# A change to a kernel

A Trainium2 kernel in raw Bass. Each change is traced through the code before it is run; then its result is given, and at the end why.

## The inputs

From the reference program:

~~~python
D_MODEL = 2048
BATCH = 1
SEQ = 256
DEPTH = 1
FOX_HEADS = 8
FOX_HEAD_DIM = 128
FOX_BLOCK = 128
GDN_HEADS = 8
GDN_HEAD_DIM = 128
GDN_CONV = 4
GDN_CHUNK = 64
MLSTM_HEADS = 8
MLSTM_QK_DIM = 64
MLSTM_V_DIM = 128
MLSTM_CHUNK = 64
D_FF = 5632
FFN_CONV = 3
N_BRANCH = 3
EPS = 1e-6
FOX_W = FOX_HEADS * FOX_HEAD_DIM
GDN_W = GDN_HEADS * GDN_HEAD_DIM
MLSTM_QK_W = MLSTM_HEADS * MLSTM_QK_DIM
MLSTM_V_W = MLSTM_HEADS * MLSTM_V_DIM
IN_SPLITS = (
    ("fox_q", FOX_W), ("fox_k", FOX_W), ("fox_v", FOX_W), ("fox_f", FOX_HEADS),
    ("gdn_qkv", 3 * GDN_W), ("gdn_z", GDN_W), ("gdn_b", GDN_HEADS), ("gdn_a", GDN_HEADS),
    ("ml_q", MLSTM_QK_W), ("ml_k", MLSTM_QK_W), ("ml_v", MLSTM_V_W),
    ("ml_i", MLSTM_HEADS), ("ml_f", MLSTM_HEADS), ("ml_o", MLSTM_V_W),
    ("gate", N_BRANCH * D_MODEL),
)
D_IN = sum(w for _, w in IN_SPLITS)
kernel_name = "hybrid_fox_gdn_mlstm_convffn"
_drawn_inputs = setup_inputs
def setup_inputs(seed: int = 0) -> dict:
    key = jax.random.key(seed)
    ks = jax.random.split(key, 24)
    f32 = jnp.float32
    resid = (2 * DEPTH) ** -0.5
    def nrm(k, shape, scale):
        return jax.random.normal(k, shape, f32) * scale
    dt = jnp.exp(jax.random.uniform(ks[6], (DEPTH, GDN_HEADS), f32, np.log(1e-3), np.log(1e-1)))
    return {
        "x": nrm(ks[0], (BATCH, SEQ, D_MODEL), 1.0),
        "norm_mix_g": 1.0 + nrm(ks[1], (DEPTH, D_MODEL), 0.02),
        "w_in": nrm(ks[2], (DEPTH, D_MODEL, D_IN), D_MODEL ** -0.5),
        "fox_f_bias": 3.0 + nrm(ks[3], (DEPTH, FOX_HEADS), 0.5),
        "gdn_conv_w": nrm(ks[4], (DEPTH, GDN_CONV, 3 * GDN_W), GDN_CONV ** -0.5),
        "gdn_a_log": jnp.log(jax.random.uniform(ks[5], (DEPTH, GDN_HEADS), f32, 1.0, 16.0)),
        "gdn_dt_bias": dt + jnp.log(-jnp.expm1(-dt)),
        "gdn_norm_g": 1.0 + nrm(ks[7], (DEPTH, GDN_HEAD_DIM), 0.02),
        "ml_i_bias": nrm(ks[8], (DEPTH, MLSTM_HEADS), 0.1),
        "ml_f_bias": jax.random.uniform(ks[9], (DEPTH, MLSTM_HEADS), f32, 3.0, 6.0),
        "ml_norm_g": 1.0 + nrm(ks[10], (DEPTH, MLSTM_V_DIM), 0.02),
        "gate_bias": nrm(ks[11], (DEPTH, N_BRANCH * D_MODEL), 0.01),
        "w_fox_proj": nrm(ks[12], (DEPTH, FOX_W, D_MODEL), FOX_W ** -0.5),
        "w_gdn_proj": nrm(ks[13], (DEPTH, GDN_W, D_MODEL), GDN_W ** -0.5),
        "w_ml_proj": nrm(ks[14], (DEPTH, MLSTM_V_W, D_MODEL), MLSTM_V_W ** -0.5),
        "w_out": nrm(ks[15], (DEPTH, D_MODEL, D_MODEL), D_MODEL ** -0.5 * resid),
        "norm_ffn_g": 1.0 + nrm(ks[16], (DEPTH, D_MODEL), 0.02),
        "w_up": nrm(ks[17], (DEPTH, D_MODEL, 2 * D_FF), D_MODEL ** -0.5),
        "ffn_conv_w": nrm(ks[18], (DEPTH, FFN_CONV, 2 * D_FF), FFN_CONV ** -0.5),
        "w_down": nrm(ks[19], (DEPTH, D_FF, D_MODEL), D_FF ** -0.5 * resid),
        "norm_final_g": 1.0 + nrm(ks[20], (D_MODEL,), 0.02),
    }
def setup_inputs(seed=0):
    import zlib
    import numpy as np
    out = dict(_drawn_inputs(seed))
    spreads = {}
    factors = {'gdn_norm_g': 28.934,
     'ml_i_bias': 64.0,
     'ml_norm_g': 36.689,
     'gate_bias': 8.0,
     'norm_ffn_g': 5.637,
     'norm_final_g': 23.796,
     'fox_f_bias': 26.544,
     'w_fox_proj': 2.902}
    for name, (base, spread) in spreads.items():
        noise = np.random.default_rng([zlib.crc32(name.encode()), seed]).standard_normal(out[name].shape)
        drawn = base * np.exp(spread * noise) if base else spread * noise
        out[name] = __import__('jax').numpy.asarray(drawn.astype(out[name].dtype))
    for name, factor in factors.items():
        out[name] = (out[name] * factor).astype(out[name].dtype)
    return out
~~~

## The kernel

This version passes the check below. Parts that the changes do not touch are left out, as marked.

~~~python
from contextlib import ExitStack
import concourse.bass as bass
from concourse import mybir
ALU = mybir.AluOpType
ACT = mybir.ActivationFunctionType
AX = mybir.AxisListType
F32 = mybir.dt.float32
F32R = mybir.dt.float32r
P = 128
SEQ = 256
D = 2048
KT = D // P
NT = SEQ // P
H = 8
HD = 128
L = 64
NC = SEQ // L
FF = 5632
FKT = FF // P
GROUPS = D // 256
EPS = 1e-6
NEG = -1e30
FOX_Q, FOX_K, FOX_V, FOX_F = 0, 1024, 2048, 3072
GDN_QKV, GDN_Z, GDN_B = 3080, 6152, 7176
ML_Q, ML_V, ML_I, ML_O, GATE = 7192, 8216, 9240, 9256, 10280
SLOTS = 4
CHUNK = 1024
UNIT = 4096
UNITS = [("gdn", GDN_QKV, 0), ("small", 0, 0)]
# ... lines 30 to 38 left out
UNIT_CHUNKS = {"small": 1, "gdn": 4, "foxqk": 4, "mlqk": 4, "foxv": 8, "mlv": 8, "z": 8, "mlo": 8, "gate": 4, "proj": 2}
CHUNKS = [(u, t) for u, (kind, _, _) in enumerate(UNITS) for t in range(UNIT_CHUNKS[kind])]
N1 = len(CHUNKS)
SMALL = 4
assert UNITS[CHUNKS[SMALL][0]][0] == "small"
def last_chunk(kind, g):
    return max(c for c, (u, _) in enumerate(CHUNKS) if UNITS[u][0] == kind and UNITS[u][2] == g)
# ... lines 46 to 49 left out
MIXED = ((2, 6), (6, 10), (10, 14), (14, 16))
RING = 3
DOWN_ROUNDS = (FKT // 2 - 1) // RING
assert DOWN_ROUNDS * RING == FKT // 2 - 1
LEVELS = 6
# ... lines 55 to 66 left out
    for tt in range(NT):
# ... lines 68 to 72 left out
    for lv in range(LEVELS):
# ... lines 74 to 102 left out
    for tt in range(NT):
# ... lines 104 to 111 left out
    for tt in range(NT):
# ... lines 113 to 134 left out
ITEMS, ACT_STEPS, DVE_STEPS = plan_items()
ITEM = {(name, args): k for k, (_, name, args) in enumerate(ITEMS)}
def hybrid_layer_kernel(nc, x, norm_mix_g, w_in, fox_f_bias, gdn_conv_w, gdn_a_log, gdn_dt_bias, gdn_norm_g,
# ... lines 138 to 140 left out
    with ctx:
        cursor = [nc.sbuf_base + (-nc.sbuf_base) % 2048]
        def small(name, shape, dt=F32):
            n = 4
            for s in shape[1:]:
                n *= s
            at = cursor[0]
            cursor[0] += n + (-n) % 64
            return nc.alloc_sbuf_tensor_at(name, shape, dt, offset=at)
# ... lines 150 to 153 left out
        ident = small("ident", [P, P])
# ... lines 155 to 168 left out
        soft_n = small("soft_n", [P, NT, 3, H])
        soft_e = small("soft_e", [P, NT, 3, H])
        neg_a = small("neg_a", [P, H])
        lf = small("lf", [P, NT, H])
        gl = small("gl", [P, NT, 2, H])
        cum = small("cum", [P, NT, 2, H])
        tot = small("tot", [P, NT, 2, H])
        fcum = small("fcum", [P, NT, H])
        beta = small("beta", [P, NT, H])
        rn = small("rn", [P, 2, NT, H])
        eg = small("eg", [P, NT, H])
        c_m = small("c_m", [P, NT, H])
        c_w = small("c_w", [P, NT, H])
        c_k = small("c_k", [P, NT, H])
        e_last = small("e_last", [P, NC, H])
        tiny = small("tiny", [P, NT, H])
        vs = small("vs", [P, NT, H])
        dmax = small("dmax", [P, NT, H])
        inter = small("inter", [P, NT, H])
        m_t = small("m_t", [P, NT, H])
        w_int = small("w_int", [P, NT, H])
        w_int8 = small("w_int8", [P, NT, H])
        e_m = small("e_m", [P, NT, H])
        bm = small("bm", [P, NT, H])
        c_kw = small("c_kw", [P, NT, H])
# ... lines 194 to 208 left out
        def part(name, unit, shape, dt=F32, skip=0):
            n = 4
            for s in shape[1:]:
                n *= s
            assert arena + unit * UNIT + skip + n <= nc.sbuf_usable_end, (name, arena, nc.sbuf_usable_end)
            return nc.alloc_sbuf_tensor_at(name, shape, dt, offset=arena + unit * UNIT + skip)
# ... lines 215 to 225 left out
        xmt = part("xmt", 14, [P, NT, H, L])
        pm_ = part("pm", 16, [P, NT, H, P])
        xp = part("xp", 16, [P, NT, H, L])
        xm = part("xm", 17, [P, NT, H, L])
        ed = part("ed", 18, [P, NT, H, P])
        sq = part("sq", 18, [P, NT, H, HD])
        nlv = part("nlv", 18, [P, NT, H, L])
# ... lines 233 to 278 left out
        ps = ctx.enter_context(nc.psum_tensor("ps", [P, 8, 512], F32))
        def sem(name):
            return ctx.enter_context(nc.semaphore(name))
        def per_slot(name):
            return [sem(f"{name}{s}") for s in range(SLOTS)]
        raw_loaded, hi_ready, lo_ready, chunk_used = (
            per_slot(n) for n in ("raw_loaded", "hi_ready", "lo_ready", "chunk_used"))
        pair_free = [sem(f"pair_free{p}") for p in range(2)]
        item_done = [sem(f"item_done{p}") for p in range(2)]
        item_free = [sem(f"item_free{p}") for p in range(2)]
        names = """ml_zero vs_ready rows_loaded g_loaded g_spread small_loaded x_again gffn_loaded gfin_loaded stored consts rows_turned cols_ready
            sums_ready rstd_ready xs_ready xt_written xt_hi xt_ready
            dve_chain act_chain pool_chain feat_ready feat_turned soft_in soft_exp soft_out beta_exp neg_exp gates_ready
            conv_ready silu_ready sq_ready norm_in norm_root norm_out
            vn_ready
            gam_raw ident_ready xp_ready xt_turned eg_ready e_masked e_exp dk_ready nt_raw nt_strict level_ready x_start kbg_ready
            egq_raw qg_ready coef_in coef_exp coef_ready vb_ready kg_ready st_ready
            mf_raw mf_ready smax_ready p_exp p_ready foxhi_ready
            me_copied me_masked mrow_ready mstat_in mstat_exp mstat_ready mtail_in mtail_exp kw_ready
            mt_raw mt_masked mt_exp mstate_ready
            gsq_in gsq_done groot_in groot_done gy_ready ghi_ready msq_in msq_done mroot_in mroot_done my_ready
            mhi_ready
            gate_in gate_sig y_ready side_hi side_ready side_used
            quarter_done x1_ready xs_pool gate_pre up_tap gate_conv u_conv up_silu h_ready
            """.split()
        S = {n: sem(n) for n in names}
        x_loaded = [sem(f"x_loaded{n}") for n in range(2 * NT)]
        xt_first = [sem(f"xt_first{tt}") for tt in range(NT)]
# ... lines 307 to 309 left out
        def load(sp, c, it, dst, src):
            s = c % SLOTS
            if c >= SLOTS:
                sp.wait_ge(lo_ready[s], c // SLOTS + it)
            sp.dma_start(dst, src).then_inc(raw_loaded[s], 16)
        def split_hi(act, c, it=0):
            s, n = c % SLOTS, (640 if c == SMALL else CHUNK)
            act.wait_ge(raw_loaded[s], 16 * (c // SLOTS + 1) + (32 if s == SMALL % SLOTS and c >= SMALL else 0) + 16 * it)
            if c >= SLOTS:
                act.wait_ge(chunk_used[s], c // SLOTS + it)
            act.activation(w_hi[:, s, 0:n], raw[:, s, 0:n], ACT.Copy).then_inc(hi_ready[s], 1)
        def split_lo(eng, c, it=0):
            s, n = c % SLOTS, (640 if c == SMALL else CHUNK)
            eng.wait_ge(hi_ready[s], c // SLOTS + 1 + it)
            eng.tensor_tensor(w_lo[:, s, 0:n], raw[:, s, 0:n], w_hi[:, s, 0:n],
                              ALU.subtract).then_inc(lo_ready[s], 1)
        def on_pool(c):
            return c % SLOTS == SLOTS - 1
        def chunk_done(eng, c, it=0):
            eng.wait_ge(chunk_used[c % SLOTS], c // SLOTS + 1 + it)
        def item_written(eng, k):
            eng.wait_ge(item_done[k % 2], k // 2 + 1)
        def item_read(eng, name, *args):
            k = ITEM[name, args]
            eng.wait_ge(item_free[k % 2], k // 2 + 1)
        def units_read(eng, kind):
            for u, unit_ in enumerate(UNITS):
                if unit_[0] == kind:
                    eng.wait_ge(pair_free[u % 2], u // 2 + 1)
        def pair(k):
            b = 4 + 2 * (k % 2)
            return ps[:, b:b + 2, :]
        def quarter_written(eng, p, c0, tt, half):
            if tt == 0:
                eng.wait_ge(S["quarter_done"], 2 * p + half + 1)
            else:
                chunk_done(eng, c0 + 2 + half)
        TURNS = ((0, 0), (0, 1), (1, 0), (1, 1), (0, 2), (1, 2), (0, 3), (1, 3))
        def turned(tt, n, lo=0):
            return (xnT[:, 4 * n:4 * n + 4, lo + tt * P:lo + tt * P + P],
                    ps[:, 4 * tt + n, :].rearrange("p (k d) -> p k d", d=P))
        FIRST = ((0, 0), (1, 0), (0, 1), (1, 1))
        def g_bank(b):
            return ps[:, 6 + b if b < 2 else b, :]
        def first_bank(tt, half):
            return {(0, 0): 4, (1, 0): 0, (0, 1): 6, (1, 1): 4}[tt, half]
        def turned_first(tt, half):
            return (xnT[:, 8 * half:8 * half + 8, tt * P:tt * P + P], xnT[:, 8 * half:8 * half + 8, SEQ + tt * P:SEQ + tt * P + P],
                    ps[:, first_bank(tt, half):first_bank(tt, half) + 2, :].rearrange("p b (k d) -> p (b k) d", d=P))
        def heads(ap):
            return ap.rearrange("p a (h d) -> p (a h) d", d=P)
        BLOCKS = (slice(0, L), slice(L, P))
        def within(ap, b):
            return ap[:, b, :].rearrange("p (h l) -> p h l", l=L)
        def over_free(ap, n):
            return ap.unsqueeze(2).to_broadcast([ap.shape[0], ap.shape[1], n])
        def over_heads(ap, n):
            return ap.unsqueeze(1).to_broadcast([ap.shape[0], n, ap.shape[1]])
        def chunk_rows(c):
            return slice(L * (c % 2), L * (c % 2) + L), c // 2
        def query(tt):
            return wq[:, tt, :, 1:3, :].rearrange("p h b l -> p h (b l)")
        def query_pair(h):
            return wq[:, :, h:h + 2, 1:3, :].rearrange("p t h b l -> p h t (b l)")
        gam, bc_ = cum[:, :, 0, :], cum[:, :, 1, :]
        i_pre = pre5[:, :, 3, :]
        @block.sync
# ... lines 377 to 379 left out
            def load_x(tt):
                for half in range(2):
                    cols_ = slice(CHUNK * half, CHUNK * half + CHUNK)
                    sp.dma_start(x_in[:, tt, cols_], xf[:, tt, cols_]).then_inc(x_loaded[2 * tt + half], 16)
# ... lines 384 to 414 left out
            def bias(dst, src):
                sp.dma_start(dst, src.partition_broadcast(P) if src.ndim == 1 else
                             src[0, :].partition_broadcast(P)).then_inc(S["small_loaded"], 16)
# ... lines 418 to 469 left out
        def _(pe):
            def mm(o, l, r, start=True, stop=True):
                return pe.matmul(o, l, r, start=start, stop=stop)
# ... lines 473 to 485 left out
            def three(o, xh, tt, s, lo, hi, start, stop):
                mm(o, xh[:, tt * P:tt * P + P], w_hi[:, s, lo:hi], start, False)
                mm(o, xh[:, tt * P:tt * P + P], w_lo[:, s, lo:hi], False, False)
                return mm(o, xh[:, SEQ + tt * P:SEQ + tt * P + P], w_hi[:, s, lo:hi], False, stop)
            def high_two(o, xh, tt, s, lo, hi, start):
                mm(o, xh[:, tt * P:tt * P + P], w_hi[:, s, lo:hi], start, False)
                mm(o, xh[:, SEQ + tt * P:SEQ + tt * P + P], w_hi[:, s, lo:hi], False, False)
            def low_one(o, xh, tt, s, lo, hi, stop):
                return mm(o, xh[:, tt * P:tt * P + P], w_lo[:, s, lo:hi], False, stop)
            def tokens(c, kt0, b0):
                s = c % SLOTS
                pe.wait_ge(hi_ready[s], c // SLOTS + 1)
                for t in range(2):
                    for tt in range(NT):
                        high_two(ps[:, b0 + tt, :], xnT[:, kt0 + t, :], tt, s, 512 * t, 512 * t + 512, kt0 + t == 0)
                pe.wait_ge(lo_ready[s], c // SLOTS + 1)
                for t in range(2):
                    for tt in range(NT):
                        last = low_one(ps[:, b0 + tt, :], xnT[:, kt0 + t, :], tt, s, 512 * t, 512 * t + 512, kt0 + t == KT - 1)
                last.then_inc(chunk_used[s], 1)
# ... lines 506 to 534 left out
            def spread(oh, vec):
                for h in range(H):
                    last = pe.transpose(oh[:, h, :], vec[:, h:h + 1].to_broadcast([P, P]), ident[:, :])
                return last
            def item(k):
# ... lines 540 to 571 left out
                    tt, = args
                    t = slice(tt * P, tt * P + P)
                    for h in range(H):
                        last = mm(oh[:, h, :], gk[:, h, t], gk[:, h, t] if name == "kk" else query(tt)[:, h, :])
                elif name == "solve_p":
                    tt, lv = args
                    if lv < LEVELS:
                        pe.wait_ge(S["level_ready"], 2 * lv + tt + 1)
                    if lv == 1:
                        pe.wait_ge(S["x_start"], tt + 1)
                    elif lv:
                        item_read(pe, "solve_x", tt, lv - 1)
                    for h in range(H * (lv > 0)):
                        for r in BLOCKS:
                            last = mm(within(o, 1)[r, h, :], xm[r, tt, h, :], ident[r, r])
                    for h in range(H * (lv < LEVELS)):
                        for r in BLOCKS:
                            last = mm(within(o, 0)[r, h, :], nlv[r, tt, h, :], xm[r, tt, h, :] if lv else ident[r, r])
                elif name == "solve_x":
                    tt, lv = args
                    item_read(pe, "solve_p", tt, lv)
                    for h in range(H):
                        for r in BLOCKS:
                            last = mm(within(o, 0)[r, h, :], xmt[r, tt, h, :], xp[r, tt, h, :])
                elif name == "wt":
                    tt, = args
                    pe.wait_ge(S["kbg_ready"], tt + 1)
                    item_read(pe, "solve_p", tt, LEVELS)
                    for h in range(H):
                        for cb, r in enumerate(BLOCKS):
                            last = mm(within(o, cb)[:, h, :], kbg[r, tt, h, :], xmt[r, tt, h, :])
                elif name == "u":
                    tt, = args
                    pe.wait_ge(S["vb_ready"], tt + 1)
                    item_read(pe, "solve_p", tt, LEVELS)
                    for h in range(H):
# ... lines 608 to 725 left out
            def turn_rows():
                pe.wait_ge(S["rows_loaded"], 16 * 9)
                for n, m in enumerate((82, 96, P, P, 8)):
                    last = pe.transpose(ps[:, 4 + n // 4, (n % 4) * P:(n % 4) * P + m], rows[0:m, n, :], ident[0:m, 0:m])
                last.then_inc(S["rows_turned"], 1)
# ... lines 731 to 734 left out
            def turn_first(n):
                tt, half = FIRST[n]
                pe.wait_ge(S["xs_ready"], (1, 3, 3, 4)[n])
                if n == 3:
                    pe.wait_ge(xt_first[0], 1)
                for t in range(8):
                    kt = 8 * half + t
                    last = pe.transpose(ps[:, first_bank(tt, half) + t // 4, (t % 4) * P:(t % 4) * P + P],
                                        xg[:, tt, kt * P:kt * P + P], ident[:, :])
                last.then_inc(S["xt_written"], 1)
# ... lines 745 to 830 left out
            def ring_round(i, n):
                for j in range(n):
                    if j % 4 == 0:
                        pe.wait_ge(S["side_ready"], i * RING + (7 + j // 4))
                    row_chunk(N4 + 4 + j, i * RING, xnT[:, j // 2, :], False)
# ... lines 836 to 840 left out
        def _(act):
            order = [0]
            def chain(ins):
                order[0] += 1
                ins.then_inc(S["act_chain"], 1)
                act.wait_ge(S["act_chain"], order[0])
            def f(o, i, fn, **kw):
                return act.activation(o, i, fn, **kw)
            def flat(ap):
                return ap.rearrange("p h d -> p (h d)")
            def first_sums(tt, half):
                act.wait_ge(x_loaded[2 * tt + half], 16)
                chain(f(x_sq[:, 0:CHUNK], x_in[:, tt, CHUNK * half:CHUNK * half + CHUNK], ACT.Square,
                        accum_out=ss[:, 0, 2 * tt + half:2 * tt + half + 1]))
                if half == 0:
                    chain(f(start_b[:, tt:tt + 1], ss[:, 0, 2 * tt:2 * tt + 1], ACT.Identity, scale=1.0 / D, bias=eps_c[:, 0:1]))
                else:
                    f(rstd[:, 0, tt:tt + 1], ss[:, 0, 2 * tt + 1:2 * tt + 2], ACT.Sqrt, scale=1.0 / D,
                      bias=start_b[:, tt:tt + 1]).then_inc(S["sums_ready"], 1)
            def first_hi(n):
                act.wait_ge(S["xt_written"], n + 1)
                hi, _, src = turned_first(*FIRST[n])
                f(hi, src, ACT.Copy).then_inc(S["xt_hi"], 1)
            def out_hi(k, half, y, col, ready):
                item_written(act, k)
                o = pair(k).rearrange("p a (h d) -> p (a h) d", d=SEQ)
                f(y[:, 4 * half:4 * half + 4, 0:SEQ], o, ACT.Identity,
                  **({"scale": cols[:, col:col + 1], "bias": 0.0} if col is not None else {"bias": 0.0})).then_inc(S[ready], 1)
            def item(k):
                _, name, args = ITEMS[k]
                o = pair(k)
                free = item_free[k % 2]
                if name == "turn":
                    g, = args
                    item_written(act, k)
                    dst = (sq if g < 4 else gkt if g < 8 else gvt)[:, :, 2 * (g % 4):2 * (g % 4) + 2, :]
                    f(dst.rearrange("p t h d -> p h t d"), o[:, 0, :].rearrange("p (h t d) -> p h t d", h=2, t=2),
                      ACT.Square if g < 4 else ACT.Copy).then_inc(free, 1)
                elif name == "gam":
                    tt, = args
                    act.wait_ge(S["gam_raw"], tt + 1)
                    f(pm_[:, tt, :, :], heads(o), ACT.Exp).then_inc(free, 1)
                    act.wait_ge(S["e_masked"], 2 * tt + 2)
                    f(ed[:, tt, :, :], ed[:, tt, :, :], ACT.Exp).then_inc(S["e_exp"], 1)
                elif name == "solve_p" and args[1] > 0:
                    tt, lv = args
                    item_written(act, k)
                    f(xmt[:, tt, :, :], within(o, 1), ACT.Copy).then_inc(S["xt_turned"] if lv < LEVELS else free, 1)
                elif name == "wt":
                    tt, = args
                    item_written(act, k)
                    f(wq[:, tt, :, 0:4:3, :], o.rearrange("p b (h l) -> p h b l", l=L), ACT.Copy,
                      scale=-1.0).then_inc(free, 1)
                elif name == "u":
                    tt, = args
                    item_written(act, k)
                    f(gvt[:, tt, :, :], heads(o), ACT.Copy).then_inc(free, 1)
                elif name == "ws":
                    c, = args
                    r, tt = chunk_rows(c)
                    other = chunk_rows(c ^ 1)[0]
                    act.wait_ge(S["vn_ready"], c)
                    f(ob[r, tt, :, :], heads(o)[other], ACT.Copy).then_inc(free, 1)
                elif name in ("s0", "s1"):
                    hg, = args
# ... lines 906 to 911 left out
                elif name == "p0":
                    hg, = args
                    item_written(act, k)
                    f(pt0[:, :, hg, :], o.rearrange("p a (h d) -> p (a h) d", d=SEQ), ACT.Copy).then_inc(free, 1)
                elif name == "p1":
                    hg, = args
                    item_written(act, k)
                    f(flat(pt1[:, hg, :, :]), o[:, 0, :], ACT.Copy).then_inc(free, 1)
                elif name == "pv":
                    out_hi(k, args[0], y_fox, None, "foxhi_ready")
                elif name == "mturn":
                    item_written(act, k)
                    f(mkt[:, :, :, :].rearrange("p t h d -> p (t h d)"), o.rearrange("p a b -> p (a b)"), ACT.Copy).then_inc(free, 1)
                elif name == "vbc":
                    tt, = args
                    item_written(act, k)
                    f(me[:, tt, :, :], heads(o), ACT.Copy).then_inc(free, 1)
                elif name == "msel":
                    if args[0] == NC - 1:
# ... lines 931 to 1040 left out
            def mixed_hi(n):
                a, b = MIXED[n]
                f(xnT[:, a:b, 0:SEQ], yT[:, a:b, :], ACT.Copy).then_inc(S["side_hi"], 1)
            def gates_round(i, last=False):
                if last:
                    act.wait_ge(S["y_ready"], GROUPS + 8)
                    f(side[:, :, 0:SEQ], yT[:, 0:2, :], ACT.Copy).then_inc(S["side_hi"], 1)
                c = N1
                for q in range(4):
# ... lines 1050 to 1087 left out
            for n, (tt, b) in enumerate(TURNS):
                act.wait_ge(S["xt_written"], 4 + 4 * tt + b + 1)
                dst, src = turned(tt, b)
                f(dst, src, ACT.Copy).then_inc(S["xt_hi"], 1)
                if n in (2, 3):
                    split_hi(act, N3 + 2 * n - 3)
            def up_round(i, last=False):
                if last:
                    act.wait_ge(S["h_ready"], 1)
                    f(side[:, :, 0:SEQ], hT[:, 0:2, :], ACT.Copy).then_inc(S["side_hi"], 1)
                for v in range(2):
                    for j in range(8):
                        split_hi(act, N3 + 8 * v + j + SLOTS, i * 4)
                        if j == 4:
                            act.wait_ge(S["gate_conv"], i * 2 + (v + 1))
                            f(usil[:, :, :], uacc[:, 0, :, :], ACT.Silu).then_inc(S["up_silu"], 1)
# ... lines 1104 to 1106 left out
            with act.Fori(0, DOWN_ROUNDS) as i:
                for j in range(4 * RING):
                    split_hi(act, N4 + SLOTS + j, i * RING)
                    if j % 4 == 0:
# ... lines 1111 to 1114 left out
                        f(xnT[:, 2 * b:2 * b + 2, 0:SEQ], hT[:, bass.ds(i * (2 * RING) + (2 + 2 * b), 2), :],
                          ACT.Copy).then_inc(S["side_hi"], 1)
            norm_rows(1, lambda: None)
        @block.vector
        def _(dve):
            order = [0]
            def chain(ins):
                order[0] += 1
                ins.then_inc(S["dve_chain"], 1)
                dve.wait_ge(S["dve_chain"], order[0])
            tt_ = dve.tensor_tensor
            def first_scale(tt, half):
                if half == 0:
                    dve.wait_ge(S["sums_ready"], tt + 1)
                    chain(dve.reciprocal(rstd[:, 0, tt:tt + 1], rstd[:, 0, tt:tt + 1]))
                dve.wait_ge(S["g_spread"], 2 * half + 2)
                at = slice(CHUNK * half, CHUNK * half + CHUNK)
                dve.scalar_tensor_tensor(xg[:, tt, at], x_in[:, tt, at], rstd[:, 0, tt:tt + 1],
                                         ps[:, 6 - 4 * half:8 - 4 * half, :].rearrange("p b n -> p (b n)"),
                                         ALU.mult, ALU.mult).then_inc(S["xs_ready"], 1)
            def first_lo(n):
                dve.wait_ge(S["xt_hi"], n + 1)
                hi, lo, src = turned_first(*FIRST[n])
                tt_(lo, src, hi, ALU.subtract).then_inc(xt_first[FIRST[n][0]], 1)
            def columns_of_rows():
                dve.wait_ge(S["rows_turned"], 1)
                dve.tensor_copy(cols[:, :], ps[:, 4, 0:82])
                dve.tensor_copy(conv_c[:, :, :].rearrange("p a b -> p (a b)"), ps[:, 4, P:P + 96])
                dve.tensor_copy(fcc[:, 0:256], ps[:, 4, 256:512])
                dve.tensor_copy(fcc[:, 256:264], ps[:, 5, 0:8]).then_inc(S["cols_ready"], 1)
                dve.wait_ge(S["cols_ready"], 1)
            def out_lo(k, half, y, col, ready):
                dve.wait_ge(S[ready], half + 1)
                o = pair(k)
                for a in range(2):
                    q = 4 * half + 2 * a
                    last = dve.scalar_tensor_tensor(
                        y[:, q:q + 2, SEQ:2 * SEQ], o[:, a, :].rearrange("p (h d) -> p h d", d=SEQ),
                        cols[:, col:col + 1] if col is not None else 1.0, y[:, q:q + 2, 0:SEQ], ALU.mult, ALU.subtract)
                last.then_inc(item_free[k % 2], 1)
            def both_parts(dst, b0):
                return dve.tensor_reduce(dst, ps[:, b0:b0 + 2, :].rearrange("p b (s t) -> p b t s", s=2), AX.X, ALU.add)
            def item(k):
# ... lines 1158 to 1166 left out
                elif name == "gam":
                    tt, = args
                    item_written(dve, k)
                    tt_(ed[:, tt, :, :], oh, over_free(cum[:, tt, 0, :], P), ALU.subtract).then_inc(S["gam_raw"], 1)
                    dve.wait_ge(S["e_exp"], tt + 1)
                    tt_(ed[:, tt, :, :], ed[:, tt, :, :], over_free(rn[:, 1, tt, :], P), ALU.mult).then_inc(S["dk_ready"], 1)
                elif name == "kk":
                    tt, = args
                    item_written(dve, k)
                    dve.wait_ge(S["dk_ready"], tt + 1)
                    for r in BLOCKS:
                        last = tt_(nt_[r, tt, :, :], oh[r, :, r], ed[r, tt, :, r], ALU.mult)
# ... lines 1179 to 1182 left out
                    tt_(aqk[:, tt, :, :], oh, ed[:, tt, :, :], ALU.mult).then_inc(free, 1)
                    item_read(dve, "gam", tt)
                    q_t = query(tt)
                    for cb in range(2):
                        dve.tensor_copy(e_last[:, 2 * tt + cb, :], pm_[:, tt, :, L * cb + L - 1])
                    tt_(q_t, q_t, pm_[:, tt, :, :], ALU.mult).then_inc(S["qg_ready"], 1)
                elif name == "solve_p" and args[1] < LEVELS:
                    tt, lv = args
                    item_written(dve, k)
                    if lv == 0:
                        dve.wait_ge(S["qg_ready"], 2)
                        dve.wait_ge(S["coef_ready"], 1)
                    tt_(xp[:, tt, :, :], within(o, 0), over_free(c_m[:, tt, :], L), ALU.mult).then_inc(S["xp_ready"], 1)
                    dve.wait_ge(S["xp_ready"], 2 * lv + tt + 1)
                    if lv == 0:
                        dve.wait_ge(S["ident_ready"], 1)
                        tt_(xm[:, tt, :, :], over_heads(ident_c[:, :], H), xp[:, tt, :, :],
                            ALU.subtract).then_inc(S["x_start"], 1)
                    else:
                        dve.wait_ge(S["xt_turned"], 2 * (lv - 1) + tt + 1)
                    dve.sem_inc(free, 1)
                elif name == "solve_x":
                    tt, lv = args
                    item_written(dve, k)
                    if lv == 1:
                        dve.wait_ge(S["x_start"], tt + 1)
                    tt_(xm[:, tt, :, :], xm[:, tt, :, :], within(o, 0), ALU.subtract).then_inc(free, 1)
                elif name == "ws":
                    c, = args
                    r, tt = chunk_rows(c)
                    item_written(dve, k)
                    item_read(dve, "u", tt)
                    tt_(gvt[r, tt, :, :], gvt[r, tt, :, :], oh[r], ALU.add).then_inc(S["vn_ready"], 1)
                elif name == "o":
                    tt, = args
                    item_written(dve, k)
                    item_read(dve, "ws", 2 * tt + 1)
                    if tt == 0:
                        r, after = chunk_rows(0)[0], chunk_rows(1)[0]
# ... lines 1222 to 1237 left out
                elif name == "fbc":
                    kt, = args
                    item_written(dve, k)
                    if kt == 0:
                        tt_(mf0[:, :, :], over_free(fcum[:, 0, :], P), oh, ALU.subtract)
                        tt_(mf1[:, :, 0:P], over_free(fcum[:, 1, :], P), oh, ALU.subtract).then_inc(free, 1)
                    else:
                        tt_(mf1[:, :, P:SEQ], over_free(fcum[:, 1, :], P), oh, ALU.subtract).then_inc(free, 1)
                elif name in ("s0", "s1"):
                    hg, = args
# ... lines 1248 to 1259 left out
                    if b == 1:
                        dve.wait_ge(S["p_exp"], 2 * hg + 2)
                        chain(dve.reciprocal(fsum[:, hg, :, :], fsum[:, hg, :, :]))
                        tt_(p0[:, hg, :, :], p0[:, hg, :, :], over_free(fsum[:, hg, 0, :], P), ALU.mult)
                        tt_(p1[:, hg, :, :], p1[:, hg, :, :], over_free(fsum[:, hg, 1, :], SEQ), ALU.mult).then_inc(S["p_ready"], 1)
                elif name == "pv":
                    out_lo(k, args[0], y_fox, None, "foxhi_ready")
# ... lines 1267 to 1277 left out
                elif name == "msel":
# ... lines 1279 to 1284 left out
                    if c == NC - 1:
                        dve.wait_ge(S["mrow_ready"], NC)
                        tt_(bm[:, :, :], bc_, m_t[:, :, :], ALU.subtract)
                        tt_(w_int[:, :, :], inter[:, :, :], m_t[:, :, :], ALU.subtract).then_inc(S["mstat_in"], 1)
                        dve.wait_ge(S["mstat_exp"], 1)
                        dve.tensor_scalar(w_int8[:, :, :], w_int[:, :, :], L ** -0.5, None, ALU.mult).then_inc(S["mstat_ready"], 1)
                elif name == "mtail":
# ... lines 1292 to 1300 left out
                    for tt in range(NT):
                        tt_(mkt[:, tt, :, :], mkt[:, tt, :, :], over_free(c_kw[:, tt, :], L), ALU.mult).then_inc(S["kw_ready"], 1)
                elif name == "mbc":
                    tt, = args
                    item_written(dve, k)
                    tt_(me[:, tt, :, :], oh, over_free(vs[:, tt, :], P), ALU.add).then_inc(free, 1)
                elif name == "mqk":
                    tt, = args
# ... lines 1309 to 1311 left out
                        def odd(t):
                            return t[:, tt, :, :].rearrange("p (j b) d -> p j b d", b=2)[:, :, q, :]
# ... lines 1314 to 1316 left out
                elif name == "qc":
# ... lines 1318 to 1320 left out
                    if c == 2:
                        item_read(dve, "sv", 0)
                    tt_(mt1[r, :, :], oh[r], over_free(w_int8[r, tt, :], HD), ALU.mult).then_inc(free, 1)
                elif name == "dc":
                    c, = args
# ... lines 1326 to 1363 left out
            def scalar_gates():
                dve.wait_ge(S["small_loaded"], 80)
                dve.wait_ge(S["feat_turned"], 1)
                tt_(pre5[:, :, :, :].rearrange("p t a h -> p t (a h)"), ps[:, 3, 0:80].rearrange("p (t n) -> p t n", n=40),
                    over_heads(bias5[:, :, :].rearrange("p a h -> p (a h)"), NT), ALU.add).then_inc(pair_free[1], 1)
                dve.wait_ge(pair_free[1], 1)
                for n, (a, sgn) in enumerate(((0, -1.0), (2, 1.0), (4, -1.0))):
                    last = dve.tensor_scalar(soft[:, :, n, :], pre5[:, :, a, :], sgn, None, ALU.mult)
                chain(last)
                sf = soft[:, :, :, :].rearrange("p t a h -> p (t a h)")
                sn = soft_n[:, :, :, :].rearrange("p t a h -> p (t a h)")
                dve.scalar_tensor_tensor(sn, sf, -1.0, sf, ALU.mult, ALU.min).then_inc(S["soft_in"], 1)
            def scalar_decays():
                sf = soft[:, :, :, :].rearrange("p t a h -> p (t a h)")
                dve.wait_ge(S["soft_out"], 1)
                chain(dve.scalar_tensor_tensor(sf, sf, 0.0, soft_e[:, :, :, :].rearrange("p t a h -> p (t a h)"),
                                               ALU.max, ALU.add))
                dve.wait_ge(S["neg_exp"], 1)
                dve.tensor_scalar(lf[:, :, :], soft[:, :, 0, :], -1.0, None, ALU.mult)
                dve.tensor_scalar(gl[:, :, 1, :], soft[:, :, 2, :], -1.0, None, ALU.mult)
                chain(dve.tensor_scalar(neg_a[:, :], neg_a[:, :], -1.0, None, ALU.mult))
                tt_(gl[:, :, 0, :], soft[:, :, 1, :], over_heads(neg_a[:, :], NT), ALU.mult).then_inc(S["gates_ready"], 1)
                chain(dve.tensor_scalar(beta[:, :, :], beta[:, :, :], 1.0, None, ALU.add))
                dve.reciprocal(beta[:, :, :], beta[:, :, :]).then_inc(S["gates_ready"], 1)
# ... lines 1388 to 1431 left out
            def mean_of(r, root_in):
                chain(tt_(rstd[:, 2:4, :], ss[:, 2:4, :], r, ALU.mult))
                chain(tt_(rstd[:, 2:4, :], rstd[:, 2:4, :], r, ALU.mult))
                dve.tensor_scalar(rstd[:, 2:4, :], rstd[:, 2:4, :], 1.0 / HD, EPS, ALU.mult, ALU.add).then_inc(root_in, 1)
            def root_of(r, root_done):
                dve.wait_ge(root_done, 1)
                chain(dve.reciprocal(rstd[:, 2:4, :], rstd[:, 2:4, :]))
                chain(tt_(rstd[:, 2:4, :], rstd[:, 2:4, :], r, ALU.mult))
            def step(name, n):
# ... lines 1441 to 1447 left out
                        chain(dve.tensor_reduce(rn[:, n, tt, :], sq[:, tt, :, :], AX.X, ALU.add))
                    dve.tensor_scalar(rn[:, n, :, :], rn[:, n, :, :], EPS, None, ALU.add).then_inc(S["norm_in"], 1)
                elif name == "norm_out":
                    dve.wait_ge(S["norm_root"], n + 1)
                    chain(dve.reciprocal(rn[:, n, :, :], rn[:, n, :, :]))
                    if n == 0:
                        chain(dve.tensor_scalar(rn[:, 0, :, :], rn[:, 0, :, :], HD ** -0.5, None, ALU.mult))
                    else:
                        item_read(dve, "cumsum")
                        chain(tt_(c_k[:, :, :], tot[:, :, 0, :], gam, ALU.subtract))
                        chain(tt_(c_m[:, :, :], beta[:, :, :], rn[:, 1, :, :], ALU.mult))
                        dve.tensor_copy(eg[:, :, :], gam).then_inc(S["coef_in"], 1)
                        dve.wait_ge(S["coef_exp"], 1)
                        chain(tt_(c_w[:, :, :], c_m[:, :, :], eg[:, :, :], ALU.mult))
                        tt_(c_k[:, :, :], c_k[:, :, :], rn[:, 1, :, :], ALU.mult).then_inc(S["coef_ready"], 1)
                elif name == "gdn_sum":
                    dve.wait_ge(S["gsq_in"], n + 1)
                    dve.tensor_reduce(ss[:, 2 + n, :], osq[:, :, :], AX.X, ALU.add).then_inc(S["gsq_done"], 1)
                elif name == "gdn_mean":
                    dve.wait_ge(S["gsq_done"], 2)
                    mean_of(rn[:, 0, :, :], S["groot_in"])
                elif name == "gdn_scale":
                    if n == 0:
                        root_of(rn[:, 0, :, :], S["groot_done"])
                    chain(tt_(gvt[:, n, :, :], gvt[:, n, :, :], over_free(rstd[:, 2 + n, :], HD), ALU.mult))
# ... lines 1473 to 1486 left out
                elif name == "ml_scale":
                    if n == 0:
                        root_of(rd[:, :, :], S["mroot_done"])
                    tt_(mv[:, n, :, :], mv[:, n, :, :], over_free(rstd[:, 2 + n, :], HD), ALU.mult).then_inc(S["my_ready"], 1)
            for p in range(2):
                dve.sem_inc(pair_read[p], 1)
# ... lines 1493 to 1506 left out
            for c, (u, t) in enumerate(CHUNKS):
# ... lines 1508 to 1517 left out
                while k < len(ITEMS) and ITEMS[k][0] == c:
                    item(k)
                    if ITEMS[k][1] == "solve_p" and ITEMS[k][2] == (1, LEVELS - 1):
                        for tt in range(NT):
                            tt_(kbg[:, tt, :, :], gkt[:, tt, :, :], over_free(c_w[:, tt, :], HD), ALU.mult).then_inc(S["kbg_ready"], 1)
                            tt_(gvt[:, tt, :, :], gvt[:, tt, :, :], over_free(beta[:, tt, :], HD), ALU.mult).then_inc(S["vb_ready"], 1)
                        for tt in range(NT):
                            dve.wait_ge(S["kbg_ready"], tt + 1)
                            tt_(gkt[:, tt, :, :], gkt[:, tt, :, :], over_free(c_k[:, tt, :], HD), ALU.mult).then_inc(S["kg_ready"], 1)
                    if ITEMS[k][1] == "pv" and ITEMS[k][2] == (1,):
                        tt_(vs[:, :, :], i_pre, bc_, ALU.subtract).then_inc(S["vs_ready"], 1)
                    k += 1
                for _, name, n in (e for e in DVE_STEPS if e[0] == c):
                    step(name, n)
            def side_lo(n, x, src):
                dve.wait_ge(S["side_hi"], n)
                tt_(x[:, :, SEQ:2 * SEQ], src, x[:, :, 0:SEQ], ALU.subtract).then_inc(S["side_ready"], 1)
            def mixed_lo(n):
                a, b = MIXED[n]
                side_lo(n + 2, xnT[:, a:b, :], yT[:, a:b, :])
# ... lines 1538 to 1571 left out
            def add_quarter(p, c0, tt, half):
                quarter_written(dve, p, c0, tt, half)
                x = x1[:, tt, CHUNK * half:CHUNK * half + CHUNK]
                tt_(x, x, ps[:, 4 * tt + 2 * half:4 * tt + 2 * half + 2, :].rearrange("p a b -> p (a b)"),
                    ALU.add).then_inc(S["x1_ready"], 1)
# ... lines 1577 to 1594 left out
            for n, (tt, b) in enumerate(TURNS):
                dve.wait_ge(S["xt_hi"], 4 + n + 1)
                dst, src = turned(tt, b, SEQ)
                tt_(dst, src, turned(tt, b)[0], ALU.subtract).then_inc(S["xt_ready"], 1)
                if n in (2, 3):
                    split_lo(dve, N3 + 2 * n - 3)
# ... lines 1601 to 1652 left out
        def _(pool):
            order = [0]
            def chain(ins):
                order[0] += 1
                ins.then_inc(S["pool_chain"], 1)
                pool.wait_ge(S["pool_chain"], order[0])
            def keep(t, cmp, base, pattern, chan, fill=0.0):
                chain(pool.affine_select(out=t, in_=t, compare_op=cmp, fill=fill, base=base, pattern=pattern,
                                         channel_multiplier=chan))
# ... lines 1662 to 1695 left out
            chain(pool.tensor_tensor(level[:, :, 0:L], level[:, :, 0:L], level[:, :, L:P], ALU.add))
            pool.tensor_tensor(ident_c[:, :], ident[:, 0:L], ident[:, L:P], ALU.add).then_inc(S["ident_ready"], 1)
            def masked(lv, tt):
                pool.tensor_tensor(nlv[:, tt, :, :], nt_[:, tt, :, :], over_heads(level[:, lv, 0:L], H),
                                   ALU.mult).then_inc(S["level_ready"], 1)
            def item(k):
                _, name, args = ITEMS[k]
                if name == "gam":
                    tt, = args
                    pool.wait_ge(S["gam_raw"], tt + 1)
                    e = ed[:, tt, :, :]
                    pool.affine_select(out=e, in_=e, compare_op=ALU.is_ge, fill=NEG, base=0,
                                       pattern=[[0, H], [1, P]], channel_multiplier=-1).then_inc(S["e_masked"], 1)
                    pool.wait_ge(S["e_masked"], 2 * tt + 1)
                    pool.memset(ed[0:L, tt, :, L:P], NEG).then_inc(S["e_masked"], 1)
                    pool.wait_ge(S["e_masked"], 2 * tt + 2)
                elif name == "qk":
                    tt, = args
# ... lines 1714 to 1760 left out
            def rounds(first, n, per):
                with pool.Fori(0, n) as i:
                    for j in range(per):
                        if on_pool(first + j + SLOTS):
                            split_lo(pool, first + j + SLOTS, i * (per // SLOTS))
            def scale_tile(p, tt):
                a = (1024, 1536)[tt]
                o = xs[:, tt, a:D]
                pool.wait_ge(S["x1_ready"], 4 * p + 2 * tt + 2)
                chain(pool.tensor_tensor(o, x1[:, tt, a:D], (gfin if p else gffn)[:, a:D], ALU.mult))
                pool.wait_ge(S["rstd_ready"], 2 * p + tt + 1)
                r = rstd[:, 1, 2 * p + tt:2 * p + tt + 1]
                pool.tensor_tensor(o, o, r.to_broadcast([P, D - a]), ALU.mult).then_inc(S["xs_pool"], 1)
            rounds(N1, GROUPS // 2, 24)
            rounds(N2, KT // 2 - 1, 4)
# ... lines 1776 to 1784 left out
_INS = ['x', 'norm_mix_g', 'w_in', 'fox_f_bias', 'gdn_conv_w', 'gdn_a_log', 'gdn_dt_bias', 'gdn_norm_g',
        'ml_i_bias', 'ml_f_bias', 'ml_norm_g', 'gate_bias', 'w_fox_proj', 'w_gdn_proj', 'w_ml_proj',
        'w_out', 'norm_ffn_g', 'w_up', 'ffn_conv_w', 'w_down', 'norm_final_g']
_OUTS = [((1, SEQ, D), 'float32')]
def kernel(**inputs):
# ... lines 1790 to 1795 left out
    for name in _INS:
        a = _np.ascontiguousarray(inputs[name])
        arrays[f"in_{name}_dram"] = a
        args.append(nc.dram_tensor(f"in_{name}_dram", a.shape, _mybir.dt.from_np(a.dtype), kind="ExternalInput").ap())
    for i, (shape, dtype) in enumerate(_OUTS):
        dt = _mybir.dt.from_np(_np.dtype(dtype))
        args.append(nc.dram_tensor(f"out_{i}_dram", shape, dt, kind="ExternalOutput").ap())
# ... lines 1803 to 1806 left out
~~~

## The check

Each version is built for the chip and then run in the instruction-level simulator with its race detector on. The run must end, and the outputs must be finite and agree with the reference within bounds. A version can fail by a data race, a semaphore race, a deadlock, NaN or inf, wrong values, a read of memory that it has not written, or a refusal by the build. The simulator fills memory that was never written with NaN and refuses most reads of bytes that still belong to an earlier tile.

## Change 1, to the kernel above

~~~diff
--- before.py
+++ after.py
@@ -178,6 +178,7 @@
         rn = small("rn", [P, 2, NT, H])
         eg = small("eg", [P, NT, H])
         c_m = small("c_m", [P, NT, H])
+        c_m2 = small("c_m2", [P, NT, H // 2, 2])
         c_w = small("c_w", [P, NT, H])
         c_k = small("c_k", [P, NT, H])
         e_last = small("e_last", [P, NC, H])
@@ -361,6 +362,10 @@
         BLOCKS = (slice(0, L), slice(L, P))
         def within(ap, b):
             return ap[:, b, :].rearrange("p (h l) -> p h l", l=L)
+        def products(o):
+            return o[:, :, 0:256].rearrange("p b (j l) -> p j b l", l=L)
+        def turned_pair(t, tt, h, cb):
+            return t[BLOCKS[h % 2], tt, 2 * (h // 2) + cb, :]
         def over_free(ap, n):
             return ap.unsqueeze(2).to_broadcast([ap.shape[0], ap.shape[1], n])
         def over_heads(ap, n):
@@ -581,18 +586,31 @@
                         pe.wait_ge(S["x_start"], tt + 1)
                     elif lv:
                         item_read(pe, "solve_x", tt, lv - 1)
-                    for h in range(H * (lv > 0)):
-                        for r in BLOCKS:
-                            last = mm(within(o, 1)[r, h, :], xm[r, tt, h, :], ident[r, r])
-                    for h in range(H * (lv < LEVELS)):
-                        for r in BLOCKS:
-                            last = mm(within(o, 0)[r, h, :], nlv[r, tt, h, :], xm[r, tt, h, :] if lv else ident[r, r])
+                    if lv == LEVELS:
+                        for h in range(H):
+                            for r in BLOCKS:
+                                last = mm(within(o, 1)[r, h, :], xm[r, tt, h, :], ident[r, r])
+                    elif lv:
+                        for j in range(H // 2):
+                            pe.transpose(o[:, j // 2, 256 + P * (j % 2):256 + P * (j % 2) + P], xm[:, tt, 2 * j:2 * j + 2, :].rearrange("p b l -> p (b l)"),
+                                         ident[:, :])
+                        for j in range(H // 2):
+                            for cross in range(2):
+                                for cb, r in enumerate(BLOCKS):
+                                    h = 2 * j + (cb ^ cross)
+                                    last = mm(o[BLOCKS[h % 2], cb, j * L:j * L + L], nlv[r, tt, h, :], xm[r, tt, h, :])
+                    else:
+                        for h in range(H):
+                            for r in BLOCKS:
+                                last = mm(within(o, 0)[r, h, :], nlv[r, tt, h, :], ident[r, r])
                 elif name == "solve_x":
                     tt, lv = args
                     item_read(pe, "solve_p", tt, lv)
-                    for h in range(H):
-                        for r in BLOCKS:
-                            last = mm(within(o, 0)[r, h, :], xmt[r, tt, h, :], xp[r, tt, h, :])
+                    for j in range(H // 2):
+                        for cross in range(2):
+                            for cb, r in enumerate(BLOCKS):
+                                h = 2 * j + (cb ^ cross)
+                                last = mm(o[r, h % 2, j * L:j * L + L], turned_pair(xmt, tt, h, cb), turned_pair(xp, tt, h, cb))
                 elif name == "wt":
                     tt, = args
                     pe.wait_ge(S["kbg_ready"], tt + 1)
@@ -885,7 +903,10 @@
                 elif name == "solve_p" and args[1] > 0:
                     tt, lv = args
                     item_written(act, k)
-                    f(xmt[:, tt, :, :], within(o, 1), ACT.Copy).then_inc(S["xt_turned"] if lv < LEVELS else free, 1)
+                    if lv < LEVELS:
+                        f(xmt[:, tt, :, :].rearrange("p (a q) l -> p a (q l)", a=2), o[:, :, 256:512], ACT.Copy).then_inc(S["xt_turned"], 1)
+                    else:
+                        f(xmt[:, tt, :, :], within(o, 1), ACT.Copy).then_inc(free, 1)
                 elif name == "wt":
                     tt, = args
                     item_written(act, k)
@@ -1192,7 +1213,11 @@
                     if lv == 0:
                         dve.wait_ge(S["qg_ready"], 2)
                         dve.wait_ge(S["coef_ready"], 1)
-                    tt_(xp[:, tt, :, :], within(o, 0), over_free(c_m[:, tt, :], L), ALU.mult).then_inc(S["xp_ready"], 1)
+                    c = c_m2[:, tt, :, :].rearrange("p j b -> p (j b)") if lv else c_m[:, tt, :]
+                    tt_(xp[:, tt, :, :].rearrange("p (j b) l -> p j b l", b=2),
+                        products(o) if lv else within(o, 0).rearrange("p (j b) l -> p j b l", b=2),
+                        c.rearrange("p (j b) -> p j b", b=2).unsqueeze(3).to_broadcast([P, H // 2, 2, L]),
+                        ALU.mult).then_inc(S["xp_ready"], 1)
                     dve.wait_ge(S["xp_ready"], 2 * lv + tt + 1)
                     if lv == 0:
                         dve.wait_ge(S["ident_ready"], 1)
@@ -1206,7 +1231,8 @@
                     item_written(dve, k)
                     if lv == 1:
                         dve.wait_ge(S["x_start"], tt + 1)
-                    tt_(xm[:, tt, :, :], xm[:, tt, :, :], within(o, 0), ALU.subtract).then_inc(free, 1)
+                    x = xm[:, tt, :, :].rearrange("p (j b) l -> p j b l", b=2)
+                    tt_(x, x, products(o), ALU.subtract).then_inc(free, 1)
                 elif name == "ws":
                     c, = args
                     r, tt = chunk_rows(c)
@@ -1457,6 +1483,9 @@
                         chain(tt_(c_k[:, :, :], tot[:, :, 0, :], gam, ALU.subtract))
                         chain(tt_(c_m[:, :, :], beta[:, :, :], rn[:, 1, :, :], ALU.mult))
                         dve.tensor_copy(eg[:, :, :], gam).then_inc(S["coef_in"], 1)
+                        for cb, r in enumerate(BLOCKS):
+                            for b, g in enumerate(BLOCKS):
+                                dve.tensor_copy(c_m2[g, :, :, cb], c_m[r, :, :].rearrange("p t (j b) -> p t j b", b=2)[:, :, :, b])
                         dve.wait_ge(S["coef_exp"], 1)
                         chain(tt_(c_w[:, :, :], c_m[:, :, :], eg[:, :, :], ALU.mult))
                         tt_(c_k[:, :, :], c_k[:, :, :], rn[:, 1, :, :], ALU.mult).then_inc(S["coef_ready"], 1)
~~~

### Trace

1. The hunks, in order:
- Adds `c_m2`, [P, 2, 4, 2] F32, 64 bytes per partition.
- Adds helpers `products(o)` (columns 0:256 of both banks of a pair) and `turned_pair` (partitions by `h % 2`, index `2*(h//2)+cb`).
- PE `solve_p`, levels 1 to 5: four full transposes into columns 256:512 of both banks, then 16 products into columns 0:256 of both banks. Levels 0 and 6 keep the old form. PE `solve_x`: 16 products into both banks.
- ACT `solve_p`, levels 1 to 5: reads `o[:, :, 256:512]` into `xmt`, increments `xt_turned`.
- DVE `solve_p`: reads `products(o)` and `c_m2` for lv > 0, writes `xp`.
- DVE `solve_x`: subtracts `products(o)` from `xm`.
- DVE `norm_out`: four copies fill `c_m2`.

2. Does the transpose layout agree with its copy? `xm[:, tt, 2j:2j+2, :]` is [128, 128] with columns (b, l). Its transpose has partition 64b + l and column 64cb + i. For j = 0 it lands in bank 0, columns 256:384; for j = 1, bank 0, 384:512; for j = 3, bank 1, 384:512. The copy views `xmt` as `p a (q l)`, so bank a and offset 128(j%2) + 64cb become head index 4a + 2(j%2) + cb = 2j + cb. For h = 7, cb = 0, `turned_pair` gives partitions 64:128, index 6. That matches.

3. Products in `solve_p`: for j = 0, cross = 0 they are (h 0, rows 0:64, out 0:64, bank 0) and (h 1, rows 64:128, out 64:128, bank 1). For cross = 1 they are (h 1, rows 0:64, out 64:128, bank 0) and (h 0, rows 64:128, out 0:64, bank 1). Head 2j+b of block cb therefore sits on partitions of b, bank cb, column 64j. `products` turns that into [p, j, cb, l], stored at `xp` index 2j + cb, as `turned_pair(xp, ...)` expects. The last trip, j = 3, ends at column 256, below the transposes at 256:512.

4. Scaling: partition row i of block b needs `c_m` of row i in block cb, head 2j + b. The copies write `c_m2[g, :, :, cb]` from `c_m[r, ...][:, :, :, b]`, with g the block of b and r the block of cb. This is the right value. All four (cb, b) pairs run, so every byte of `c_m2` is written. Each copy has one input and 32-aligned start partitions, so the change of partitions brings no two-input quadrant mismatch.

5. Is `c_m2` written before it is read? `c_m` is chained before the copies. The copies precede a chained `c_w` operation and the `c_k` operation that raises `coef_ready`, and DVE waits `coef_ready` at level 0, before any level-1 read. The Vector queue is FIFO, with several waited instructions in between. Closed.

6. `solve_x`: K lies on the block of h % 2 for both operands, the output is on block cb, bank h % 2, column 64j. `products(o)` is then [p, j, b, l] with b the head's parity, and `xm` viewed `(j b) l` matches. The product is (xm^T)^T times xp per head and block, as before. Level 0 still writes `xp` in the plain form, and only `xm` start uses it. Level 6 still writes bank 1 in plain form for `wt` and `u`.

7. Can PE row tiles collide in one bank? In `solve_p` rows 0:64 always write bank 0 and rows 64:128 bank 1. In `solve_x` rows of block h % 2 write bank h % 2. Different row tiles never share a bank. The transposes before them occupy all rows. Each matmul has start and stop true and no group accumulates across calls, so a cleared written-bit loses nothing.

8. `xmt` reuse: ACT writes it at level lv after `item_written(act, k)`. The PE reached that item only after `item_read(pe, "solve_x", tt, lv - 1)`, which follows the completed `solve_x` product. PE `solve_x` waits `item_free` of `solve_p`, raised by `dve.sem_inc(free, 1)` after both `xp_ready` and `xt_turned`. The counts are unchanged: one `xt_turned` and one `xp_ready` per tt at each of levels 1 to 5, so no deadlock appears.

9. Who reads the pair's banks at once? Take `solve_p` (0, 1), item k, pair banks B and B+1, where B is 4 or 6. ACT runs `item_written(act, k)` and then reads `o[:, :, 256:512]`: both banks, all 128 partitions. DVE runs `item_written(dve, k)` and then reads `products(o)`, which is `o[:, :, 0:256]`: both banks, all 128 partitions. Both waits are met by the same increment of `item_done[k % 2]`.

10. Does another wait separate them? For lv = 1 DVE has no wait between `item_written` and the `xp` multiply; the `qg_ready` and `coef_ready` waits belong to lv 0 only. The wait on `xt_turned` stands after the multiply, and ACT waits on nothing that DVE raises from it (`xp_ready` is not waited on ACT's printed path). The two reads are unordered on every level 1 to 5.

11. Before the change DVE read `within(o, 0)`, bank B, and ACT read `within(o, 1)`, bank B+1, so the same lack of order was harmless. The columns are still disjoint, but the Trainium skill's PSUM page states that two engines on one bank × quadrant at once raise a collision, reads against reads and disjoint columns included, with wrong data for the readers. Disjoint columns therefore do not save it.

12. Do other items treat this as a hazard? In `gam` ACT waits `gam_raw` before `f(pm_[:, tt, :, :], heads(o), ACT.Exp)`, although its input does not depend on DVE's result; that orders it after DVE's read of the same pair. `out_lo` waits for `out_hi`, and `first_lo` for `xt_hi`. These printed shared-bank reads are ordered, and the new ones are not.

13. Legality: `products(o)` has three free dimensions (j step 64, bank step 512, l), and the broadcast of `c` has the same shape. Each DVE operation has one PSUM input. The fp32 transposes have fp32 output in a 128-column region of one bank. Space grows by 64 bytes; the total cannot be formed from the printed lines.

14. Weighing: the algebra, scaling, PE bank assignment and semaphore counts hold. The remaining fault is the unordered ACT and DVE access to the same two banks, released by one semaphore event in every `solve_p` from level 1 to 5. The forecast is a PSUM bank conflict, reported as a race. The residual doubt is whether the detector counts a read against a read.

Verdict before the run: it fails with a data race (chance of passing: 17 in 100).

### Result

The version failed with a data race.

~~~text
PsumBankConflict: PSUM bank conflict (core 0): DVE READ(ps) and the earlier Activation READ(ps) both use PSUM bank 6, partitions 0-31, and nothing orders them: the earlier instruction is Activation instruction #123 and engine DVE is only synchronized with Activation instructions through #122.
Prior Instruction I-7779 : ACT Activation wait:S[item_done1]>=11 out=[dt.float32@xmt_119_set:[[1024, 128], [1, 512]]] in=[dt.float32@ps_set+3328:[[4096, 128], [512, 2], [1, 256]], 0, 1, 0] func=ActivationFunctionType.Copy  update:S[xt_turned]++1
Current Instruction I-9408 : DVE TensorTensor wait:S[item_done1]>=11 out=[dt.float32@xp_121_set:[[1024, 128], [1, 512]]] in=[dt.float32@ps_set+3072:[[4096, 128], [64, 4], [512, 2], [1, 64]], dt.float32@c_m2_80_set:[[16, 128], [1, 8], [0, 64]]] op=AluOpType.mult  update:S[xp_ready]++1
~~~

## Trying a fix

Steps 9 to 11 found this fault. `item_done1` at 11 is item 21, pair 1, so bank 6: Activation #123 reads from `ps_set+3328`, column 256, and I-9408 from +3072, column 0. DVE needs the existing `xt_turned` wait before its multiply; step 8 keeps its count.

~~~diff
--- before.py
+++ after.py
@@ -1214,4 +1214,6 @@
                         dve.wait_ge(S["qg_ready"], 2)
                         dve.wait_ge(S["coef_ready"], 1)
+                    else:
+                        dve.wait_ge(S["xt_turned"], 2 * (lv - 1) + tt + 1)
                     c = c_m2[:, tt, :, :].rearrange("p j b -> p (j b)") if lv else c_m[:, tt, :]
                     tt_(xp[:, tt, :, :].rearrange("p (j b) l -> p j b l", b=2),
@@ -1224,6 +1226,4 @@
                         tt_(xm[:, tt, :, :], over_heads(ident_c[:, :], H), xp[:, tt, :, :],
                             ALU.subtract).then_inc(S["x_start"], 1)
-                    else:
-                        dve.wait_ge(S["xt_turned"], 2 * (lv - 1) + tt + 1)
                     dve.sem_inc(free, 1)
                 elif name == "solve_x":
~~~

The ACT copy raises `xt_turned` on completion, so the DVE read of both banks now follows it on levels 1 to 5. ACT needs only `item_done` there, so no cycle arises, and the item is still freed after both reads. No count or space total changes. The remaining risk is a fault hidden behind this stop, such as wrong products or a conflict between PE writes; steps 2 to 7 argue against it. Chance of passing: 88 in 100.

The patched version passed the check.

The run confirms that ordering ACT's copy before DVE's multiply closes the reported conflict. The pass also bears out the products and the counts, in the simulator only, since the patched version was not run on a chip. The patch cures the fault and keeps the whole change. It gives up the overlap of the two reads within an item. A wait on `xp_ready` in ACT before its copy would order them the other way; no run tested that.

## Why change 1 failed

The deciding rule is in the Trainium skill's PSUM page: two engines on one bank × quadrant collide, reads against reads and disjoint columns included, and the readers mostly get wrong data. Before the change, separate banks protected these lines: DVE read `within(o, 0)` and ACT read `within(o, 1)`. By that page, a chip would raise the collision error and could return wrong values whenever the reads overlap (not run).

The trace in hindsight. Steps 9 to 11 decided it, with the right cause.

Step 7 is false in "Different row tiles never share a bank". At level 0 both row blocks write `within(o, 0)[r, h, :]`, and at level 6 both write `within(o, 1)[r, h, :]`; there only the partitions differ. Its sentence "In `solve_p` rows 0:64 always write bank 0 and rows 64:128 bank 1" holds for the products of levels 1 to 5 only.

Step 8 is false at level 1 in "only after `item_read(pe, "solve_x", tt, lv - 1)`". The code waits `S["x_start"]` there.

The first result settles the doubt in step 14: a read against a read is counted. Step 13 left the space total open; the failing version built and reached the simulator, and the patched version passed. `plan_items` is left out, but item 21 is `solve_p` (0, 1), the case that step 9 takes.

To carry over. When a change repacks PSUM so that two engines, reading or writing, access a common bank and quadrant, list each engine's banks and quadrants and find the wait, or chain of waits, that orders the two accesses. Disjoint columns do not replace that order; separate banks or quadrants do.
